# A change to a kernel

A Trainium2 kernel in raw Bass. Each change is traced through the code before it is run; then its result is given, and at the end why.

## The inputs

From the reference program:

~~~python
D_MODEL = 2048
BATCH = 1
SEQ = 256
DEPTH = 2
N_A = DEPTH // 2
N_B = DEPTH - N_A
SSM_WIDTH = D_MODEL
SSM_GROUP = 16
SSM_GROUPS = SSM_WIDTH // SSM_GROUP
SSM_STATE = 64
N_HEADS = 16
N_KV = 4
HPG = N_HEADS // N_KV
HEAD_DIM = D_MODEL // N_HEADS
ATT_WIDTH = N_HEADS * HEAD_DIM
N_BRANCH = 3
CMP_LEN = 32
CMP_STRIDE = 16
SEL_LEN = 64
SEL_TOPK = 16
WINDOW = 512
WIN_QBLOCK = 128
SEL_QCHUNK = 32
SEL_BONUS = 1e3
NEG = -1e30
EPS = 1e-6
DEPTH_2 = 1
GDN_HEADS = 8
GDN_HEAD_DIM = 128
GDN_WIDTH = GDN_HEADS * GDN_HEAD_DIM
GDN_CONV = 4
GDN_CHUNK = 64
MOBA_HEADS = 8
MOBA_HEAD_DIM = 128
MOBA_WIDTH = MOBA_HEADS * MOBA_HEAD_DIM
MOBA_BLOCK = 256
MOBA_TOPK = 3
MOBA_Q_CHUNK = 16
REL_BUCKETS = 32
REL_MAX_DIST = 2048
D_FF = ((8 * D_MODEL // 3 + 255) // 256) * 256
PROJ_SPLITS = (GDN_WIDTH,) * 4 + (GDN_HEADS,) * 2 + (MOBA_WIDTH,) * 3 + (D_MODEL,) * 2
D_PROJ = sum(PROJ_SPLITS)
RMS_EPS = 1e-6
NEG_INF = -1e30
_drawn_inputs = setup_inputs
def setup_inputs(seed=0):
    out = dict(first_inputs(seed))
    for name, value in second_inputs(seed + 1).items():
        if name != "x":
            out[name + "_2"] = value
    return out
def setup_inputs(seed=0):
    import zlib
    import numpy as np
    out = dict(_drawn_inputs(seed))
    spreads = {}
    factors = {'norm_g': 8.0,
     'mod_b': 8.0,
     'ssm_lam_re': 8.0,
     'ssm_b_glu': 8.0,
     'kv_norm_g': 8.0,
     'kv_mod_b': 8.0,
     'cmp_pe': 8.0,
     'cmp_b1': 8.0,
     'cmp_b2': 26.499,
     'q_norm_w_2': 6.084,
     'k_norm_w_2': 5.703}
    for name, (base, spread) in spreads.items():
        noise = np.random.default_rng([zlib.crc32(name.encode()), seed]).standard_normal(out[name].shape)
        drawn = base * np.exp(spread * noise) if base else spread * noise
        out[name] = __import__('jax').numpy.asarray(drawn.astype(out[name].dtype))
    for name, factor in factors.items():
        out[name] = (out[name] * factor).astype(out[name].dtype)
    return out
~~~

## The kernel

This version passes the check below. Parts that the changes do not touch are left out, as marked.

~~~python
import math
from contextlib import ExitStack
import numpy as np
import concourse.bass as bass
import concourse.mybir as mybir
F32 = mybir.dt.float32
ALU = mybir.AluOpType
ACT = mybir.ActivationFunctionType
AX_X = mybir.AxisListType.X
ds = bass.ds
P = 128
T = 256
TT = T // P
D = 2048
KD = D // P
QUARTER = KD // 4
RING = 4
SLOT_COLS = 256
SLOT = KD * SLOT_COLS
G, N, CG = 128, 64, 16
STILES = G * N // P
SBLOCKS = STILES // 4
HEADS, KV, HPG, DH = 16, 4, 4, 128
NCMP, CMP_LEN, CMP_STRIDE = 15, 32, 16
GH, CH = 8, 64
# ... lines 26 to 41 left out
for _name, _n in COLS:
    COL[_name] = (sum(n for _, n in COLS[:len(COL)]), _n)
NCOLS = sum(n for _, n in COLS)
CONSTS = [("ident", 128), ("causal", 256), ("cum", 128), ("same", 128), ("decay_neg", 128),
          ("strict", 64), ("cmp_neg", 30), ("cmp_one", 30), ("iota", 256)]
CON = {}
# ... lines 48 to 64 stand in the diff
LBASE = {n: sum(c for _, c in LATE[:k]) for k, (n, _) in enumerate(LATE)}
LCOUNT = dict(LATE)
LSLOTS = sum(c for _, c in LATE)
EARLY = sum(n for _, n in ORDER)
# ... lines 69 to 71 left out
SPLIT_INDEX = {x: m for m, x in enumerate(SPLITS)}
# ... lines 73 to 75 left out
def build(nc, t):
    ctx = ExitStack()
    with ctx:
        def sb(name, shape):
            return ctx.enter_context(nc.sbuf_tensor(name, shape, F32))
        def sem(name):
            return ctx.enter_context(nc.semaphore(name))
        ring = sb("ring", [P, RING, SLOT])
        xT = sb("xT", [P, KD, T])
        hT = sb("hT", [P, KD, T])
        arena = sb("arena", [P, 6 * 4096])
# ... lines 87 to 93 left out
        w_gate = sb("w_gate", [P, KD, 48])
        w_beta = sb("w_beta", [P, KD, 16])
# ... lines 96 to 100 left out
        mod = sb("mod", [P, 128])
        gain = sb("gain", [P, KD])
        rstd = sb("rstd", [P, T])
        small = sb("small", [P, 328])
        bank = [ctx.enter_context(nc.psum_tensor(f"bank{k}", [P, 512], F32)) for k in range(RING)]
        aux = ctx.enter_context(nc.psum_tensor("aux", [P, 2048], F32))
        def B(k, lo=0, n=4096):
            return arena[:, 4096 * k + lo:4096 * k + lo + n]
        def tiles(ap):
            return ap.rearrange("p (j n) -> p j n", n=T)
        def col(name, lo=0, n=None):
            o, m = COL[name]
            return cols[:, o + lo:o + lo + (m - lo if n is None else n)]
# ... lines 114 to 116 left out
        ident = cst("ident")
        def A(k, lo=0, n=512):
            return aux[:, 512 * k + lo:512 * k + lo + n]
# ... lines 120 to 123 left out
        SH0, SC0, GT0, KSH, KSC, SH1, SC1, GT1 = (mod[:, 16 * k:16 * k + 16] for k in range(8))
        cols_in = sem("cols_in")
        x_in = sem("x_in")
        x_again = sem("x_again")
        params_in = sem("params_in")
        weights_in = [sem(f"weights_in{k}") for k in range(RING)]
        products = sem("products")
        slot_free = [sem(f"slot_free{k}") for k in range(RING)]
        acc_ready = sem("acc_ready")
        acc_used = sem("acc_used")
        c_ready = sem("c_ready")
# ... lines 135 to 141 stand in the diff
        h_ready = sem("h_ready")
        x_ready = sem("x_ready")
        stored = sem("stored")
        def wait_free(eng, n, r):
            eng.wait_ge(slot_free[n % RING], r + n // RING + 1)
        def wait_landed(eng, n, r):
            eng.wait_ge(weights_in[n % RING], 16 * r + 16 * (n // RING + 1))
        def load(sp, n, r, src):
            dst, from_ = src
            wait_free(sp, n, r)
# ... lines 152 to 159 stand in the diff
                    for x, (n, r) in enumerate(mod_slots(name, i, p)):
                        load(sp, n, r, mod_src(i, 2 * PAIRS[name] + 2 * p + x))
# ... lines 162 to 167 left out
        def tiles_of(name, count=SLOT):
            view = t["t_" + name]
            def src(i, k):
                from_ = view[k:k + 1] if isinstance(i, int) and i == 0 else view[ds(4 * i + k, 1)]
                return (lambda slot: slot[:, 0:count]), from_.rearrange("o p n -> (o p) n")
            return src
        def steps(eng, name, body, count=None):
            count = DENSE[name] if count is None else count
            if count // 4 > 1:
                with eng.Fori(0, count // 4) as i:
                    for k in range(4):
                        body(i, k)
            else:
                for k in range(count - count % 4):
                    body(0, k)
            for k in range(count - count % 4, count):
                body(0, k)
# ... lines 185 to 190 stand in the diff
            wait_landed(pe, n, r)
            wait_free(pe, n, r)
            return n % RING
        def dense(pe, name, act, kd=KD, ready=None):
            def body(i, k):
                s = slot_ready(pe, name, i, k)
                w = ring[:, s, :].rearrange("p (j n) -> p j n", n=SLOT_COLS)
                for f in range(2):
                    for j in range(kd):
                        if ready and k == 0 and f == 0 and j % ready[2] == 0:
                            pe.wait_ge(ready[0], ready[1] + j // ready[2] + 1)
                        last = nc.tensor.matmul(bank[s][:, T * f:T * f + T], w[:, j, P * f:P * f + P], act[:, j, :],
                                                start=j == 0, stop=j == kd - 1)
                last.then_inc(products, 1)
            if name not in TURNS:
                steps(pe, name, body)
                return
            pairs = DENSE[name] // 2
            for m in range(DENSE[name]):
                body(m // 4, m % 4)
# ... lines 211 to 216 stand in the diff
            for f in range(2):
                for j in range(KD):
                    if ready and f == 0 and j % QUARTER == 0:
                        pe.wait_ge(ready[0], ready[1] + j // QUARTER + 1)
                    last = nc.tensor.matmul(bank[s][:, T * f:T * f + T], w[:, j, P * f:P * f + P], act[:, j, :],
                                            start=j == 0, stop=j == KD - 1)
            last.then_inc(products, 1)
        def dense_piece(s, act, first, count):
# ... lines 225 to 229 left out
            if first + count == 2 * KD:
                last.then_inc(products, 1)
        def dense_rows(pe, name, act):
            def body(i, k):
# ... lines 234 to 239 left out
                last.then_inc(products, 1)
# ... lines 241 to 244 left out
        def mod_pair(dve, name, i, k):
# ... lines 246 to 260 left out
            for s in (s0, s1):
                nc.vector.nop().then_inc(slot_free[s], 1)
        def mod_columns(pe, name, i, k):
            def column(x, f):
                at = 512 * MOD_BANK[name] + 4 * k + 2 * x + f
                return aux[:, slice(8 * i + at, 8 * i + at + 1) if isinstance(i, int) else ds(8 * i + at, 1)]
            pe.wait_ge(acc_ready, 2 * i + TURNS[name] + k + 1)
            for x in range(2):
                for f in range(2):
                    last = nc.tensor.matmul(column(x, f), ACC[name][:, k % 2, x, P * f:P * f + P], ones[:, 0:1],
                                            start=True, stop=True)
            last.then_inc(acc_used, 1)
# ... lines 273 to 280 left out
            nc.vector.tensor_tensor(mod[:, at:at + 16], A(MOD_BANK[name], 0, 16), col("mod_b", at, 16), ALU.add)
            dve.drain()
        def mod_rows(n, out):
            w = ring[:, n % RING, :].rearrange("p (j n) -> p j n", n=SLOT_COLS)
            for a in range(KD // 4):
                for q in range(4):
                    j = 4 * a + q
                    last = nc.tensor.matmul(out[32 * q:32 * q + 32, :], c_act[:, j:j + 1].to_broadcast([P, 32]), w[:, j, :],
                                            start=a == 0, stop=a == KD // 4 - 1)
            last.then_inc(rows_ready_m, 1)
        def mod_row_columns(stage, dst):
            for f in range(2):
                last = nc.tensor.matmul(dst[:, f:f + 1], stage[:, P * f:P * f + P], sel[:], start=True, stop=True)
            last.then_inc(cols_ready, 1)
# ... lines 295 to 302 left out
        def drain_to(act, name, dst, func=ACT.Copy, scale=1.0):
            def body(i, k):
                s = product_ready(act, name, i, k)
                at = slice(2 * k, 2 * k + 2) if isinstance(i, int) else ds(8 * i + 2 * k, 2)
                nc.scalar.activation(dst[:, at, :], bank[s][:].rearrange("p (f n) -> p f n", f=2), func,
                                     scale=scale).then_inc(slot_free[s], 1)
            steps(act, name, body)
        def wait_drained(eng, name):
            n = BASE[name] + COUNT[name] - 1
            eng.wait_ge(slot_free[n % RING], n // RING + 2)
# ... lines 313 to 341 left out
        SUMS = {"out": 1, "o": 2, "out2": 3}
# ... lines 343 to 403 left out
        GAINED = {"o": B(5), "out2": B(3)}
        gained_ready = sem("gained_ready")
        def pe_ahead(pe, name, w, out):
            x, ready = tiles(GAINED[name]), 8 * (SUMS[name] - 2)
# ... lines 408 to 472 left out
        def dve_rstd(dve, k):
            dve.wait_ge(std_ready, k + 1)
            nc.vector.reciprocal(rstd[:], rstd[:])
            dve.drain()
        def dve_modulated(dve, dst, g, scale, shift, r=None, signal=True):
# ... lines 478 to 539 left out
        def late_load(sp, name, k, count=SLOT):
# ... lines 541 to 546 left out
        def late_stream(sp, name, first=0, last=None):
# ... lines 548 to 556 left out
        def late_plain(pe, name, k, act, first=0, count=None, ready=None, rows=False):
# ... lines 558 to 575 left out
        def late_weights(name, k):
            n, half = LBASE[name] + k, late_half(name)
            return late_raw[n % LRING][:, 0:512 * half].rearrange("p (j a f n) -> p a f j n", a=2, f=2, n=P)
        def late_two_sums(name, k):
            m, half = SPLIT_INDEX[name, k], late_half(name)
# ... lines 581 to 591 left out
        def late_split(pe, name, k, x, t_all, halves, first=0, count=None):
            n, m, half = LBASE[name] + k, SPLIT_INDEX[name, k], late_half(name)
# ... lines 594 to 635 left out
        def dve_sums(dve, name, k, parts=(0, 1)):
# ... lines 637 to 639 left out
            if 0 in parts:
                if m == 0:
                    wait_early(dve, (EARLY + LRING) % RING)
# ... lines 643 to 657 left out
        def dve_join(dve, name, k, to):
            v, n, m = nc.vector, LBASE[name] + k, SPLIT_INDEX[name, k]
            one, two = late_bank(n)
            dst = to.rearrange("p f n -> p (f n)")
# ... lines 662 to 704 left out
        _flat = w_gate[:].rearrange("p j n -> p (j n)")
# ... lines 706 to 708 left out
                    E[:, 1024:2048].rearrange("p (j n) -> p j n", n=P)]
# ... lines 710 to 716 stand in the diff
                             (small[64:128, 0:64], t["log_step"][1:2, :].to_broadcast([64, 64]))):
                sp.dma_start(dst, src).then_inc(cols_in, 16)
            for dst, src in ((con[:, 0:NCON], t["con"]), (xT[:], t["xT"])):
                sp.dma_start(dst, src).then_inc(x_in, 16)
# ... lines 721 to 728 stand in the diff
                sp.dma_start(dst, src).then_inc(params_in, 16)
        def act_start(act):
            for k in range(RING):
                act.nop().then_inc(slot_free[k], 1)
            act.wait_ge(cols_in, 48)
            nc.scalar.activation(c_act[:], col("c"), ACT.Silu).then_inc(c_ready, 1)
        def dve_start(dve):
            nc.vector.memset(ones[:], 1.0)
            nc.vector.memset(eps[:], EPS)
            dve.wait_ge(x_in, 32)
# ... lines 739 to 800 stand in the diff
        dt, mag, turns, c_re, c_im = (small[:, 64 * k:64 * k + 64] for k in range(5))
# ... lines 802 to 810 left out
        bT_ready = sem("bT_ready")
        bT_kept = sem("bT_kept")
# ... lines 813 to 823 left out
        k0_ready = sem("k0_ready")
# ... lines 825 to 834 left out
        def dve_ssm_params(dve):
# ... lines 836 to 885 left out
            v.tensor_tensor(t4, t3, c_im, ALU.mult)
            v.tensor_tensor(t5, t2, c_re, ALU.mult)
            dve.drain()
            v.tensor_tensor(t6, t0, t1, ALU.subtract)
            v.tensor_tensor(t7, t4, t5, ALU.add)
# ... lines 891 to 897 stand in the diff
                v.tensor_tensor(g(re), g(x_re), bc(a_re, 2 * CG), ALU.mult)
# ... lines 899 to 904 stand in the diff
                dve.drain()
                v.tensor_tensor(im, im, tmp, ALU.add)
# ... lines 907 to 922 stand in the diff
                    at = slice(32 * (4 * b + k), 32 * (4 * b + k) + 32)
                    last = nc.tensor.matmul(A(2 + m, 32 * b, 32)[32 * k:32 * k + 32, :], BB[2 + m][:, at], c[:, at],
                                            start=True, stop=True)
            if b == SBLOCKS - 1:
# ... lines 927 to 933 stand in the diff
            dve.drain()
# ... lines 935 to 940 left out
        def act_trig(act, b):
# ... lines 942 to 950 left out
            nc.scalar.activation(COS[b % 2], COS[b % 2], ACT.Copy, scale=-2.0, bias=1.0).then_inc(trig_ready, 1)
# ... lines 952 to 959 left out
        def act_ssm(act):
            def finish(b):
                act.wait_ge(ysum_ready, b + 1)
                nc.scalar.activation(u_all[:, b, :], u_all[:, b, :], ACT.Gelu_apprx_tanh).then_inc(y_kept, 1)
            for b in range(SBLOCKS):
# ... lines 965 to 968 left out
                if b % 2:
                    i, k, n, m, row, turn = z_place(b)
# ... lines 971 to 978 stand in the diff
            nc.scalar.activation(B(1), B(1), ACT.Silu).then_inc(z_kept, 1)
        def pe_ssm(pe):
# ... lines 981 to 990 left out
            def outputs(b):
# ... lines 992 to 1000 left out
                for m, (c, z, r) in enumerate(((CA_RE, zc, 0), (CA_RE, zs, 1), (CA_IM, zs, 0), (CA_IM, zc, 1))):
                    for k in range(4):
                        rows, at = slice(32 * k, 32 * k + 32), 32 * (4 * b + k)
                        nc.tensor.matmul(y[rows, 1:P], c[:, at:at + 32], z[:, k, r, 0:P - 1], start=False, stop=m == 3)
                for m, (c, z, r) in enumerate(((C_RE, zc, 0), (C_RE, zs, 1), (C_IM, zs, 0), (C_IM, zc, 1))):
                    for k in range(4):
# ... lines 1007 to 1013 stand in the diff
                    outputs(b - 1)
                if b + 1 < SBLOCKS:
# ... lines 1016 to 1020 left out
                if b % 2 == 0:
                    if m:
                        old, old_turn = row_place(m - 1)
                        wait_free(pe, old + RING, old_turn)
# ... lines 1025 to 1029 left out
            wait_free(pe, row + RING, turn)
            mod_row_columns(rstd[:], z_rows[:, 256 + 14:256 + 16])
        def dve_turns(dve, b):
            dve.wait_ge(turns_ready, b + 1)
            nc.vector.tensor_scalar(ROUNDED, PH, ROUND, ROUND, ALU.add, ALU.subtract).then_inc(rounded, 1)
        def dve_ssm(dve):
# ... lines 1036 to 1040 left out
            v.nop().then_inc(bu_used, 1)
            dve_turns(dve, 1)
            for b in range(SBLOCKS):
# ... lines 1044 to 1048 left out
                dve.wait_ge(frac_ready, min(b + 2, SBLOCKS))
# ... lines 1050 to 1067 left out
                v.tensor_tensor(zc[:, :, 0, :], z[:, :, 0, :], co3, ALU.mult)
                v.scalar_tensor_tensor(zc[:, :, 1, :], z[:, :, 1, :], -1.0, co3, ALU.mult, ALU.mult)
# ... lines 1070 to 1076 stand in the diff
        def pool_ssm(pool):
            g = nc.gpsimd
            def turns_of(b):
# ... lines 1080 to 1086 left out
                g.tensor_tensor(PH, PH, ROUNDED, ALU.subtract).then_inc(frac_ready, 1)
            pool.wait_ge(angle_ready, 1)
            pool.wait_ge(x_in, 32)
            pool.wait_ge(h_ready, 4)
# ... lines 1091 to 1100 left out
        def act_glu(act):
            s_all = tiles(B(2))
            def body(i, k):
# ... lines 1104 to 1110 left out
                last.then_inc(slot_free[s], 1)
            steps(act, "glu", body)
        def dve_glu(dve):
            for s in range(DENSE["glu"]):
# ... lines 1115 to 1120 left out
                dve.wait_ge(slot_free[n % RING], r + n // RING + 2)
# ... lines 1122 to 1124 left out
        def pool_glu(pool):
            pool.wait_ge(y_kept, SBLOCKS)
# ... lines 1127 to 1138 left out
        vg = W[:, 1024:1536].rearrange("p (b t n) -> p b t n", b=2, t=TT)
        vcg = W[0:NCMP, 1536:1664]
# ... lines 1141 to 1147 stand in the diff
        vc_kept = sem("vc_kept")
        gates_ready = sem("gates_ready")
# ... lines 1150 to 1170 left out
        def act_kv(act):
            drain_to(act, "kv", tiles(B(4)))
            def body(i, k):
                s = product_ready(act, "kvrow", i, k)
                nc.scalar.copy(v_row[:, k // 2, :, SLOT_COLS * (k % 2):SLOT_COLS * (k % 2) + SLOT_COLS],
                               bank[s][:].rearrange("p (t n) -> p t n", t=TT)).then_inc(slot_free[s], 1)
            steps(act, "kvrow", body)
        def dve_cmp_in(dve):
            wait_drained(dve, "kv")
# ... lines 1180 to 1185 left out
        def pe_cmp(pe):
            pe.wait_ge(cmp_ready, 1)
            for k in range(2):
# ... lines 1189 to 1194 left out
                last.then_inc(products, 1)
# ... lines 1196 to 1201 left out
        def act_cmp(act):
            for k in range(2):
                s = product_ready(act, "cmp", 0, k)
                nc.scalar.activation(hid[:, k, :], bank[s][:, 0:60], ACT.Gelu_apprx_tanh,
                                     bias=col("cmp_b1", k, 1)).then_inc(hid_act, 1)
                act.wait_ge(hid_act, k + 1)
                act.nop().then_inc(slot_free[s], 1)
            act.wait_ge(cmp_out, 1)
            nc.scalar.activation(kcT, A(1, 0, 60), ACT.Identity, bias=col("cmp_b2", 0, 1)).then_inc(kc_kept, 1)
        def dve_cmp(dve):
            dve.wait_ge(cmp_out, 1)
            nc.vector.tensor_tensor(vcr.rearrange("p (h d) -> p h d", h=KV),
# ... lines 1214 to 1219 stand in the diff
                    last = nc.tensor.matmul(A(3, T, T)[32 * q:32 * q + 32, :], w_gate[:, k, first:first + 32], hT[:, k, :],
# ... lines 1221 to 1230 left out
        def act_gates_raw(act):
            act.wait_ge(gates_summed, 1)
            nc.scalar.copy(gate_rows, A(3, T, T)).then_inc(gates_raw, 1)
# ... lines 1234 to 1244 left out
        def dve_zc(dve):
            nc.vector.tensor_tensor(gate_fold, ident[:, 0:64], ident[:, 64:128], ALU.add).then_inc(folds_ready, 1)
# ... lines 1247 to 1709 left out
        def sp_solve(sp):
# ... lines 1711 to 1717 left out
            src = Ls.rearrange("h c j i -> (h c) (j i)")
            for c in range(4):
                dst = arena[:, 5 * 4096:6 * 4096]
                dst = bass.AP(tensor=dst.tensor, offset=dst[c:c + 1].offset, ap=[[dst.ap[0][0] * 4, 32], [1, 4096]])
# ... lines 1722 to 1837 left out
        def dve_scan(dve):
# ... lines 1839 to 1843 left out
            for h in range(GH):
                dve.wait_ge(h2_staged, h + 1)
                dve.wait_ge(rows_ready, h + 1)
                for f in range(TT):
                    r = slice(P * f, P * f + P)
                    v.tensor_scalar(kbg[:, r], A(0, P * f, P), scal[:, f:f + 1], None, ALU.mult)
                    for c in range(2):
                        half = slice(CH * c, CH * c + CH)
# ... lines 1852 to 1912 left out
        def dve_norms(dve):
# ... lines 1914 to 1922 left out
            for s in range(2):
# ... lines 1924 to 1930 left out
                v.scalar_tensor_tensor(r, r, (q_scaled, col("k_norm"))[s], aux[:], ALU.mult, ALU.mult).then_inc(norm_used, 1)
# ... lines 1932 to 1935 left out
            v.scalar_tensor_tensor(x, x, col("o_norm"), aux[:], ALU.mult, ALU.mult).then_inc(norm_used, 1)
# ... lines 1937 to 1949 left out
        rel_ready = sem("rel_ready")
# ... lines 1951 to 1959 stand in the diff
            sp.wait_ge(head_done, GH + 1)
# ... lines 1961 to 1967 left out
        def sp_bias(sp):
            sp.wait_ge(rel_out, 32)
            sp.wait_ge(norm_sums, 1)
            R = t["scratch_R"]
            sp.dma_start(B(2, 3072, 2 * P), t["flips"]).then_inc(bias_in, 16)
            for f, first, n in ((0, 0, P), (1, P, T)):
                src = bass.AP(tensor=R.tensor, offset=P - P * f, ap=[[1, P], [512, GH], [1, n]])
                sp.dma_start(bias[:, :, first:first + n], src).then_inc(bias_in, 16)
# ... lines 1976 to 1981 left out
        def act_bias(act):
            act.wait_ge(rel_ready, 1)
            nc.scalar.copy(by_dist[0], A(3, 0, T)[0:GH])
            nc.scalar.copy(by_dist[1], A(3, T, T)[0:GH]).then_inc(rel_kept, 1)
        def act_qkb(act):
            act.wait_ge(conv_ready, 6)
            for name, dst in (("qb", tiles(B(0, 0, 2048))), ("kb", tiles(B(0, 2048, 2048)))):
                for s in range(LCOUNT[name]):
                    late_drain(act, name, s, two_tiles(dst, s))
            for s in range(LCOUNT["vb"]):
                if s == 3:
                    act_bias(act)
                late_drain(act, "vb", s, vb_row[:, :, SLOT_COLS * s:SLOT_COLS * s + SLOT_COLS])
# ... lines 1995 to 2004 left out
        def act_moba(act):
            for u, (g, f) in enumerate(MB):
# ... lines 2007 to 2010 left out
                nc.scalar.copy(mPT[:, 0:512 * (f + 1)], aux[:, 1024:1024 + 512 * (f + 1)]).then_inc(pT_kept, 1)
# ... lines 2012 to 2113 left out
        HALF = KD // 2
        PAIRED = KF // 2
        CHUNKS = [(0, HALF), (HALF, HALF), (2 * HALF, PAIRED - 2 * HALF)]
# ... lines 2117 to 2142 left out
        def weights(n, half=HALF):
            return ffn_slot[n % FRING][:, 0:4 * half * P].rearrange("p (j a f n) -> p a f j n", a=2, f=2, n=P)
        def sums(n, half=HALF):
            return [x[:, 0:half * P].rearrange("p (j n) -> p j n", n=P) for x in combo[n % 2]]
        def sp_ffn(sp):
            def load(n, from_, half=HALF):
                sp.dma_start(ffn_slot[n % FRING][:, 0:4 * half * P], from_).then_inc(f_in[n % FRING], 16)
# ... lines 2150 to 2160 left out
            with sp.Fori(0, LOOPS_DOWN) as i:
                for r in range(6):
                    first, half = CHUNKS[r % 3]
# ... lines 2164 to 2166 left out
        def pe_products(n, pair, half, x, halves, begins=True, ends=True):
# ... lines 2168 to 2178 left out
        def pe_ffn(pe):
# ... lines 2180 to 2193 left out
            with pe.Fori(0, LOOPS_DOWN) as i:
                for r in range(6):
                    m, c = r // 3, r % 3
                    first, half = CHUNKS[c]
# ... lines 2198 to 2222 left out
        def dve_combos(dve, n, landed, used, half=HALF):
# ... lines 2224 to 2307 left out
        @block.sync
# ... lines 2309 to 2319 stand in the diff
            stream(sp, "kvrow", tiles_of("kvrow"))
            stream(sp, "cmp", tiles_of("cmp"))
            stream_mixed(sp, "q", tiles_of("q"), mod_tiles)
# ... lines 2323 to 2339 left out
            for q in range(4):
                at = slice(QUARTER * q, QUARTER * q + QUARTER)
                sp.wait_ge(x_ready, 1 + 3 * 8 + QUARTER // 2 * (q + 1))
                sp.dma_start(t["out"][:, at, :], xT[:, at, :]).then_inc(stored, 16)
            sp.wait_ge(stored, 16 * 4)
        @block.tensor
# ... lines 2346 to 2352 stand in the diff
            pe_residual(pe, "out", tiles(B(2)), (glu_ready, 0, 2))
            dense(pe, "kv", tiles(B(0)), ready=(h_ready, 4, QUARTER))
            dense_rows(pe, "kvrow", tiles(B(0)))
            pe_cmp(pe)
            dense(pe, "q", hT, ready=(h_ready, 8, QUARTER))
# ... lines 2358 to 2364 left out
            for s in range(LCOUNT["gdn"]):
# ... lines 2366 to 2369 left out
                if s == AHEAD - 1:
                    pe.wait_ge(h_ready, 16)
# ... lines 2372 to 2420 left out
        def _(act):
            act_start(act)
# ... lines 2423 to 2430 stand in the diff
            act_kv(act)
            act_cmp(act)
            drain_to(act, "q", q_all, ACT.Copy, SCALE)
# ... lines 2434 to 2479 left out
        def _(pool):
# ... lines 2481 to 2486 left out
        def _(dve):
            dve_start(dve)
# ... lines 2489 to 2503 stand in the diff
            dve_cmp(dve)
# ... lines 2505 to 2507 left out
            nc.vector.tensor_tensor(gain[:], col("final_g"), col("mix_g"), ALU.mult)
# ... lines 2509 to 2561 left out
def ring_tiles(x, w_qg, w_in, kv):
    def cut(w):
        return w.reshape(-1, P, w.shape[1] // SLOT_COLS, SLOT_COLS).transpose(2, 1, 0, 3).reshape(w.shape[1] // SLOT_COLS, P, -1)
    def part(w, first, name):
        return cut(w[:, first:first + SLOT_COLS * (COUNT | LCOUNT)[name]])
    z_first = D + 48
# ... lines 2568 to 2574 stand in the diff
        "q": cut(w_qg[:, 0:D]), "zc": part(w_qg, z_first, "zc"),
        "zs": zs.reshape(2, 4, 2, P, SLOT).swapaxes(0, 1).reshape(16, P, SLOT),
        "o": cut(x["nsa_w_o"][0]), "gdn": part(w_in, 0, "gdn"), "za": part(w_in, 3072, "za"),
        "qb": part(w_in, 4112, "qb"), "kb": part(w_in, 4112 + D // 2, "kb"), "vb": part(w_in, 6160, "vb"),
        "ga": part(w_in, 7184, "ga"), "gb": part(w_in, 9232, "gb"), "gb2": part(w_in, 9232 + D // 2, "gb2"),
# ... lines 2580 to 2583 left out
def lay_out(x):
# ... lines 2585 to 2602 left out
    kv = x["w_kv"].reshape(D, 6, 512)[:, [0, 1, 2, 4, 3, 5]].reshape(D, 3072)
# ... lines 2604 to 2622 left out
    out |= {"t_" + n: w for n, w in ring_tiles(x, w_qg, w_in, kv).items()}
# ... lines 2624 to 2639 left out
~~~

## The check

Each version is built for the chip and then run in the instruction-level simulator with its race detector on. The run must end, and the outputs must be finite and agree with the reference within bounds. A version can fail by a data race, a semaphore race, a deadlock, NaN or inf, wrong values, a read of memory that it has not written, or a refusal by the build. The simulator fills memory that was never written with NaN and refuses most reads of bytes that still belong to an earlier tile.

## Change 1, to the kernel above

~~~diff
--- before.py
+++ after.py
@@ -48,17 +48,18 @@
 for _name, _n in CONSTS:
     CON[_name] = (sum(n for _, n in CONSTS[:len(CON)]), _n)
 NCON = sum(n for _, n in CONSTS)
-ORDER = [("mod0", 16), ("u", 16), ("z", 16), ("glu", 16), ("out", 16), ("kv", 16), ("kvrow", 4),
+ORDER = [("mod0", 20), ("u", 8), ("z", 16), ("glu", 16), ("out", 16), ("kv", 16), ("kvrow", 4),
          ("cmp", 2), ("q", 16)]
 BASE = {}
 for _name, _n in ORDER:
     BASE[_name] = sum(n for _, n in ORDER[:len(BASE)])
 COUNT = dict(ORDER)
 MIXED = ("u", "z", "glu", "out", "kv", "q")
-DENSE = {n: 0 if n == "mod0" else c // 2 if n in MIXED else c for n, c in ORDER}
+DENSE = {n: 0 if n == "mod0" else 8 if n == "u" else c // 2 if n in MIXED else c for n, c in ORDER}
 PBASE = {n: sum(DENSE[m] for m, _ in ORDER[:k]) for k, (n, _) in enumerate(ORDER)}
 PAIRS = {"mod0": 0} | {n: 8 + 4 * k for k, n in enumerate(MIXED)}
 ROWS = ("mod0", "z")
+MOD0 = 16
 LATE = [("zc", 8), ("zs", 16), ("o", 8), ("gdn", 12), ("za", 4), ("qb", 4), ("kb", 4), ("vb", 4),
         ("ga", 8), ("gb", 4), ("gb2", 4), ("bra", 8), ("brb", 8), ("out2", 8)]
 LRING = 3
@@ -135,7 +136,6 @@
         sel_ready = sem("sel_ready")
         rows_ready_m = sem("rows_ready_m")
         cols_ready = sem("cols_ready")
-        mod_ready = sem("mod_ready")
         sq_ready = sem("sq_ready")
         ms_ready = sem("ms_ready")
         std_ready = sem("std_ready")
@@ -152,8 +152,39 @@
             sp.dma_start(dst(ring[:, n % RING, :]), from_).then_inc(weights_in[n % RING], 16)
         def stream(sp, name, src):
             steps(sp, name, lambda i, k: load(sp, BASE[name] + k, i, src(i, k)), COUNT[name])
-        def stream_mod0(sp, src):
-            steps(sp, "mod0", lambda i, k: load(sp, BASE["mod0"] + k, i, src(i, k)), COUNT["mod0"])
+        def mod0_slot(m):
+            q, x = m // QUARTER, m % QUARTER
+            return 5 * q + x, 8 * (x // 2) + 2 * q + x % 2
+        def whole(name, k):
+            return (lambda slot: slot[:, 0:SLOT]), t["t_" + name][k]
+        def stream_mod0(sp):
+            for q in range(4):
+                for m in range(QUARTER * q, QUARTER * q + QUARTER):
+                    n, tile = mod0_slot(m)
+                    load(sp, n, 0, whole("mod", tile))
+                load(sp, 5 * q + 4, 0, whole("uk", q))
+        U_ROOMS = [arena[:, 4096:8192], xT[:].rearrange("p j n -> p (j n)")]
+        u_in = [sem(f"u_in{q}") for q in range(2)]
+        u_drained = sem("u_drained")
+        def sp_u_rest(sp):
+            def dense_load(m):
+                if m == 0:
+                    sp.wait_ge(k0_ready, 1)
+                elif m == 1:
+                    sp.wait_ge(h_ready, 4)
+                else:
+                    sp.wait_ge(products, 4 + m - 1)
+                sp.dma_start(U_ROOMS[m % 2], t["t_u"][m]).then_inc(u_in[m % 2], 16)
+            def pair_load(p):
+                for x, (n, r) in enumerate(mod_slots("u", p // 2, p % 2)):
+                    load(sp, n, r, whole("mod", 2 * PAIRS["u"] + 2 * p + x))
+            dense_load(0)
+            pair_load(0)
+            dense_load(1)
+            pair_load(1)
+            for p in (2, 3):
+                dense_load(p)
+                pair_load(p)
         def stream_mixed(sp, name, src, mod_src):
             with sp.Fori(0, COUNT[name] // 8) as i:
                 def rows(p):
@@ -185,6 +216,8 @@
         def place(name, i, k):
             return (BASE[name] + 4 * (k // 2) + 3 * (k % 2), 2 * i) if name in MIXED else (BASE[name] + k, i)
         def mod_slots(name, i, k):
+            if name == "u":
+                return [(BASE[name] + 2 * k + x, i) for x in range(2)]
             return [(BASE[name] + 4 * k + (2 - x if name == "q" else 1 + x), 2 * i) for x in range(2)]
         def slot_ready(pe, name, i, k):
             n, r = place(name, i, k)
@@ -211,6 +244,43 @@
                 if m % 2 == 0 and m:
                     mod_columns(pe, name, (m // 2 - 1) // 2, (m // 2 - 1) % 2)
             mod_columns(pe, name, (pairs - 1) // 2, (pairs - 1) % 2)
+        def pe_u_slice(pe, q):
+            n = 5 * q + 4
+            wait_landed(pe, n, 0)
+            pe.wait_ge(h_ready, q + 1)
+            w = ring[:, n % RING, :].rearrange("p (j n) -> p j n", j=QUARTER)
+            for o in range(8):
+                for j in range(QUARTER):
+                    last = nc.tensor.matmul(bank[o // 2][:, T * (o % 2):T * (o % 2) + T], w[:, j, P * o:P * o + P],
+                                            hT[:, QUARTER * q + j, :], start=q == 0 and j == 0 and o % 2 == 0,
+                                            stop=q == 3 and j == QUARTER - 1 and o % 2 == 1)
+                if q == 3 and o % 2:
+                    last.then_inc(products, 1)
+                elif q < 3 and o == 7:
+                    last.then_inc(slot_free[n % RING], 1)
+                if q in TURNED:
+                    pe_transposed(pe, 8 * TURNED.index(q) + o)
+        def pe_u_rest(pe):
+            for m in range(4):
+                pe.wait_ge(u_in[m % 2], 16 * (m // 2 + 1))
+                pe.wait_ge(u_drained, m + 1)
+                w = U_ROOMS[m % 2].rearrange("p (j n) -> p j n", n=SLOT_COLS)
+                for f in range(2):
+                    for j in range(KD):
+                        last = nc.tensor.matmul(bank[m][:, T * f:T * f + T], w[:, j, P * f:P * f + P], hT[:, j, :],
+                                                start=j == 0, stop=j == KD - 1)
+                last.then_inc(products, 1)
+                if m:
+                    mod_columns(pe, "u", (m - 1) // 2, (m - 1) % 2)
+            mod_columns(pe, "u", 1, 1)
+        def act_u(act, first):
+            for m in range(first, first + 4):
+                act.wait_ge(products, m + 1)
+                if m == 3:
+                    act.nop().then_inc(slot_free[(BASE["u"] - 1) % RING], 1)
+                act.wait_ge(params_in, 16 * N_PARAMS)
+                nc.scalar.activation(u_all[:, 2 * m:2 * m + 2, :], bank[m % 4][:].rearrange("p (f n) -> p f n", f=2),
+                                     ACT.Copy).then_inc(u_drained, 1)
         def dense_slot(pe, name, i, k, act, ready=None):
             s = slot_ready(pe, name, i, k)
             w = ring[:, s, :].rearrange("p (j n) -> p j n", n=SLOT_COLS)
@@ -710,7 +780,7 @@
         bra_halves = four(hT[:].rearrange("p j n -> p (j n)")[:, 0:2048], 4)
         brb_halves = four(hT[:].rearrange("p j n -> p (j n)")[:, 2048:4096], 4)
         ZC_H, O_H, H_H, H_H3, BRA_H, BRB_H, OUT2_H = range(1, 8)
-        N_PARAMS = 5
+        N_PARAMS = 4
         def sp_start(sp):
             for dst, src in ((cols[:], t["cols"]),
                              (small[0:64, 0:64], t["log_step"][0:1, :].to_broadcast([64, 64])),
@@ -721,8 +791,7 @@
             for dst, name in ((RAW_RE, "b_re"), (RAW_IM, "b_im"), (C_RE, "ssm_c_re"), (C_IM, "ssm_c_im")):
                 sp.dma_start(dst, t[name]).then_inc(ssm_in, 16)
         def sp_params(sp):
-            for dst, src in ((w_gate[:].rearrange("p j n -> p (j n)"), t["w_gate"]),
-                             (w_beta[:].rearrange("p j n -> p (j n)"), t["w_beta"]),
+            for dst, src in ((w_beta[:].rearrange("p j n -> p (j n)"), t["w_beta"]),
                              (cmp_w2[:], t["cmp_w2"].rearrange("k a b -> a k b")),
                              (cmp_b2r, t["cmp_b2v"].to_broadcast([NCMP, P])),
                              (gdn_rows[:], t["gdn_rows"].to_broadcast([P, 16]))):
@@ -739,62 +808,61 @@
             nc.vector.reduce_sum(sel[:], ident.rearrange("p (a b) -> p a b", b=32)[:, :, 0], AX_X).then_inc(sel_ready, 1)
             dve.drain().then_inc(x_ready, 1)
         ROW_STAGE = [W[:, SLOT_COLS * k:SLOT_COLS * k + SLOT_COLS] for k in range(2)]
-        FIRST_TURNED = 8
+        TURNED = (1, 2)
+        MOD_ROWS = A(1, T, T)
         def pe_mod0(pe):
             pe.nop().then_inc(acc_used, 2)
             pe.wait_ge(c_ready, 1)
             pe.wait_ge(sel_ready, 1)
-            for n in range(COUNT["mod0"]):
-                if n > 1:
-                    wait_free(pe, n + RING - 2, 0)
-                wait_landed(pe, n, 0)
-                mod_rows(n, bank[n % 2][:, 0:SLOT_COLS])
-                if n:
-                    wait_free(pe, n + RING - 1, 0)
-                    mod_row_columns(ROW_STAGE[(n - 1) % 2], A(1, 2 * n - 2, 2))
-                if n >= FIRST_TURNED:
-                    for b in range(2):
-                        pe_transposed(pe, 2 * (n - FIRST_TURNED) + b)
-            wait_free(pe, n + RING, 0)
-            mod_row_columns(ROW_STAGE[n % 2], A(1, 2 * n, 2))
+            def columns(m):
+                n, tile = mod0_slot(m)
+                wait_free(pe, n + RING, 0)
+                mod_row_columns(ROW_STAGE[m % 2], A(1, 2 * tile, 2))
+            for q in range(4):
+                for m in range(QUARTER * q, QUARTER * q + QUARTER):
+                    n, _ = mod0_slot(m)
+                    wait_landed(pe, n, 0)
+                    mod_rows(n, MOD_ROWS)
+                    columns(m)
+                pe_u_slice(pe, q)
             pe.wait_ge(bT_kept, SBLOCKS)
         def act_mod0(act):
-            for n in range(COUNT["mod0"]):
-                if n > 1:
-                    act.wait_ge(cols_ready, n - 1)
-                act.wait_ge(rows_ready_m, n + 1)
-                nc.scalar.copy(ROW_STAGE[n % 2], bank[n % 2][:, 0:SLOT_COLS]).then_inc(slot_free[n % RING], 1)
-                if n >= FIRST_TURNED:
-                    for b in range(2):
-                        act_transposed(act, 2 * (n - FIRST_TURNED) + b)
-        def dve_mod0_bias(dve):
-            dve.wait_ge(cols_ready, COUNT["mod0"])
-            nc.vector.tensor_tensor(mod[:, 0:32], A(1, 0, 32), col("mod_b", 0, 32), ALU.add)
-            dve.drain()
-        def dve_norm0(dve):
-            nc.vector.scalar_tensor_tensor(gain[:], SC0, 1.0, col("norm_g", 0, 16), ALU.add, ALU.mult)
+            for q in range(4):
+                for m in range(QUARTER * q, QUARTER * q + QUARTER):
+                    if m > 1:
+                        act.wait_ge(cols_ready, m - 1)
+                    act.wait_ge(rows_ready_m, m + 1)
+                    nc.scalar.copy(ROW_STAGE[m % 2], MOD_ROWS).then_inc(slot_free[mod0_slot(m)[0] % RING], 1)
+                if q in TURNED:
+                    for b in range(8):
+                        act_transposed(act, 8 * TURNED.index(q) + b)
+        def dve_norm0(dve, q):
+            first = QUARTER * q
+            at = slice(first, first + QUARTER)
+            dve.wait_ge(cols_ready, QUARTER * q + QUARTER)
+            nc.vector.tensor_tensor(SH0[:, at], A(1, first, QUARTER), col("mod_b", first, QUARTER), ALU.add)
+            nc.vector.tensor_tensor(SC0[:, at], A(1, 16 + first, QUARTER), col("mod_b", 16 + first, QUARTER), ALU.add)
+            dve.drain()
+            nc.vector.scalar_tensor_tensor(gain[:, at], SC0[:, at], 1.0, col("norm_g", first, QUARTER), ALU.add, ALU.mult)
             x4 = xT[:].rearrange("p j (c s) -> p j s c", s=2)
             h4 = hT[:].rearrange("p j (s c) -> p j s c", s=2)
             r4 = rstd[:].rearrange("p (o c s) -> p o s c", o=1, s=2).to_broadcast([P, QUARTER, 2, P])
-            for q in range(4):
-                at = slice(QUARTER * q, QUARTER * q + QUARTER)
-                nc.vector.tensor_tensor(h4[:, at], x4[:, at], r4, ALU.mult)
-                dve.drain()
-                for j in range(QUARTER * q, QUARTER * q + QUARTER):
-                    last = nc.vector.tensor_scalar(hT[:, j, :], hT[:, j, :], gain[:, j:j + 1], SH0[:, j:j + 1],
-                                                   ALU.mult, ALU.add)
-                last.then_inc(h_ready, 1)
+            nc.vector.tensor_tensor(h4[:, at], x4[:, at], r4, ALU.mult)
+            dve.drain()
+            for j in range(first, first + QUARTER):
+                last = nc.vector.tensor_scalar(hT[:, j, :], hT[:, j, :], gain[:, j:j + 1], SH0[:, j:j + 1],
+                                               ALU.mult, ALU.add)
+            last.then_inc(h_ready, 1)
             dve.drain()
         u_all, z_all = tiles(B(0)), tiles(B(1))
-        hflat = hT[:].rearrange("p j n -> p (j n)")
         xflat = xT[:].rearrange("p j n -> p (j n)")
-        RAW_RE, RAW_IM = hflat[:, 0:2048], hflat[:, 2048:4096]
+        RAW_RE, RAW_IM = B(3, 0, 2048), B(3, 2048, 2048)
         BB = [arena[:, 2048 * k:2048 * k + 2048] for k in range(4)]
         BT = arena[:, 2 * 4096:4 * 4096].rearrange("p (b n) -> p b n", n=512)
         C_RE, C_IM, CA_RE, CA_IM = (arena[:, 4 * 4096 + 2048 * k:4 * 4096 + 2048 * k + 2048] for k in range(4))
         Z = [xflat[:, 1024 * k:1024 * k + 1024] for k in range(2)]
         MS, ZC = xflat[:, 2048:3072], xflat[:, 3072:4096]
-        ROUNDED = MS[:, 0:512]
+        ROUNDED = w_gate[:].rearrange("p j n -> p (j n)")[:, 0:512]
         ZS, K0, PH = E[:, 0:1024], E[:, 1024:1536], E[:, 1536:2048]
         NSIN = [W[:, 1024 * k:1024 * k + 512] for k in range(2)]
         COS = [W[:, 1024 * k + 512:1024 * k + 1024] for k in range(2)]
@@ -891,7 +959,7 @@
             dve.drain()
         def dve_ssm_matrices(dve):
             v = nc.vector
-            def scaled(re, im, x_re, x_im, a_re, a_im):
+            def scaled(re, im, x_re, x_im, a_re, a_im, between=None):
                 def g(x):
                     return x.rearrange("p (a n) -> p a n", n=2 * CG)
                 tmp = E[:]
@@ -899,6 +967,8 @@
                 v.tensor_tensor(g(tmp), g(x_im), bc(a_im, 2 * CG), ALU.mult)
                 v.tensor_tensor(g(im), g(x_im), bc(a_re, 2 * CG), ALU.mult)
                 dve.drain()
+                if between:
+                    between()
                 v.tensor_tensor(re, re, tmp, ALU.subtract)
                 dve.drain()
                 v.tensor_tensor(g(tmp), g(x_re), bc(a_im, 2 * CG), ALU.mult)
@@ -907,16 +977,17 @@
                 dve.drain()
             dve.wait_ge(ssm_in, 64)
             scaled(BB[0], BB[1], RAW_RE, RAW_IM, t6, t7)
-            scaled(BB[2], BB[3], RAW_RE, RAW_IM, c_re, c_im)
+            dve_rstd(dve, 0)
+            scaled(BB[2], BB[3], RAW_RE, RAW_IM, c_re, c_im, lambda: dve_norm0(dve, 0))
             v.nop().then_inc(bb_ready, 1)
             scaled(CA_RE, CA_IM, C_RE, C_IM, t3, t2)
         def pe_transposed(pe, b):
             pe.wait_ge(bb_ready, 1)
-            if b > 1:
-                pe.wait_ge(bT_kept, b - 1)
+            if b:
+                pe.wait_ge(bT_kept, b)
             at = slice(P * b, P * b + P)
             for m in range(4):
-                last = nc.tensor.transpose(bank[2 + b % 2][:, P * m:P * m + P], BB[m][:, at], ident)
+                last = nc.tensor.transpose(A(0, P * m, P), BB[m][:, at], ident)
             last.then_inc(bT_ready, 1)
             for m, c in ((0, C_RE), (1, C_IM)):
                 for k in range(4):
@@ -927,7 +998,7 @@
                 last.then_inc(k0_ready, 1)
         def act_transposed(act, b):
             act.wait_ge(bT_ready, b + 1)
-            nc.scalar.copy(BT[:, b, :], bank[2 + b % 2][:]).then_inc(bT_kept, 1)
+            nc.scalar.copy(BT[:, b, :], A(0)).then_inc(bT_kept, 1)
         def dve_k0(dve):
             dve.wait_ge(k0_ready, 1)
             nc.vector.tensor_copy(K0, A(2))
@@ -971,8 +1042,8 @@
                     s = product_ready(act, "z", i, k)
                     nc.scalar.copy(z_all[:, 2 * m:2 * m + 2, :],
                                    bank[s][:].rearrange("p (f n) -> p f n", f=2)).then_inc(slot_free[s], 1)
-                    act.wait_ge(rows_ready_m, COUNT["mod0"] + m + 1)
-                    act.wait_ge(cols_ready, COUNT["mod0"] + m)
+                    act.wait_ge(rows_ready_m, MOD0 + m + 1)
+                    act.wait_ge(cols_ready, MOD0 + m)
                     nc.scalar.copy(rstd[:], z_rows[:, 0:SLOT_COLS]).then_inc(slot_free[row % RING], 1)
             finish(SBLOCKS - 1)
             act.drain()
@@ -1007,7 +1078,7 @@
                         rows, at = slice(32 * k, 32 * k + 32), 32 * (4 * b + k)
                         last = nc.tensor.matmul(y[rows, P:2 * P], c[:, at:at + 32], z[:, k, r, :], start=m == 0, stop=m == 3)
                 last.then_inc(y_ready, 1)
-            wait_drained(pe, "u")
+            pe.wait_ge(u_drained, 8)
             inputs(0)
             for b in range(SBLOCKS):
                 if b:
@@ -1070,7 +1141,7 @@
                 dve.drain().then_inc(turned, 1)
             finish(SBLOCKS - 1)
         def dve_z_bias(dve):
-            dve.wait_ge(cols_ready, COUNT["mod0"] + 8)
+            dve.wait_ge(cols_ready, MOD0 + 8)
             at = 4 * PAIRS["z"]
             nc.vector.tensor_tensor(mod[:, at:at + 16], z_rows[:, 256:272], col("mod_b", at, 16), ALU.add)
             dve.drain()
@@ -1141,7 +1212,6 @@
         SS, PP, PT = B(5, 1024, 1024), B(5, 2048, 1024), B(5, 3072, 1024)
         mx, rc = small[:, 96:100], small[:, 100:104]
         cmp_ready = sem("cmp_ready")
-        hid_ready = sem("hid_ready")
         hid_act = sem("hid_act")
         cmp_out = sem("cmp_out")
         kc_kept = sem("kc_kept")
@@ -1214,6 +1284,7 @@
                                     A(2)[0:NCMP].rearrange("p (h d) -> p h d", h=KV),
                                     rep(cmp_b2r, KV), ALU.add).then_inc(vc_kept, 1)
         def pe_gates(pe):
+            pe.wait_ge(x_again, 32)
             for j in range(KD // 2):
                 for q in range(4):
                     k, first = j + KD // 2 * (q // 2), 16 * (q % 2)
@@ -1951,9 +2022,7 @@
         rel_kept = sem("rel_kept")
         rel_out = sem("rel_out")
         bias_in = sem("bias_in")
-        bias_ready = sem("bias_ready")
         qkb_ready = sem("qkb_ready")
-        yb_ready = sem("yb_ready")
         mix_ready = sem("mix_ready")
         mSS, mPP, mPT = W[:, 0:1024], W[:, 1024:2048], E[:, 0:1024]
         def sp_rel(sp):
@@ -2309,11 +2378,13 @@
         def _(sp):
             sp_start(sp)
             mod_tiles = tiles_of("mod")
-            stream_mod0(sp, mod_tiles)
+            stream_mod0(sp)
             sp_params(sp)
-            for name in ("u", "z", "glu"):
+            sp_u_rest(sp)
+            for name in ("z", "glu"):
                 stream_mixed(sp, name, tiles_of(name), mod_tiles)
             sp.wait_ge(y_kept, SBLOCKS)
+            sp.dma_start(w_gate[:].rearrange("p j n -> p (j n)"), t["w_gate"]).then_inc(x_again, 16)
             sp.dma_start(xT[:], t["xT"]).then_inc(x_again, 16)
             for name in ("out", "kv"):
                 stream_mixed(sp, name, tiles_of(name), mod_tiles)
@@ -2346,7 +2417,7 @@
         def _(pe):
             pe_mean_square(pe, B(2))
             pe_mod0(pe)
-            dense(pe, "u", hT, ready=(h_ready, 0, QUARTER))
+            pe_u_rest(pe)
             pe_ssm(pe)
             pe.wait_ge(y_kept, SBLOCKS)
             dense(pe, "glu", u_all)
@@ -2423,8 +2494,9 @@
             act_ssm_params(act)
             act_mean_square(act, B(2))
             act_mod0(act)
+            act_u(act, 0)
             act_trig(act, 0)
-            drain_to(act, "u", u_all)
+            act_u(act, 4)
             act_ssm(act)
             act_glu(act)
             act_residual(act, "out", tiles(B(3)), 1)
@@ -2489,15 +2561,15 @@
             dve_ssm_params(dve)
             dve.wait_ge(c_ready, 1)
             dve_ssm_matrices(dve)
-            dve_rstd(dve, 0)
+            for q in (1, 2):
+                dve_norm0(dve, q)
             dve_k0(dve)
-            dve_mod0_bias(dve)
-            dve_norm0(dve)
+            dve_norm0(dve, 3)
             dve_turns(dve, 0)
             dve_mods(dve, "u")
             dve_ssm(dve)
             dve_glu(dve)
-            dve.wait_ge(x_again, 16)
+            dve.wait_ge(x_again, 32)
             dve_residual(dve, "out", tiles(B(3)), GT0)
             dve_norm1(dve)
             dve_cmp_in(dve)
@@ -2568,7 +2640,8 @@
     zs = cut(w_qg[:, z_first + D:z_first + 3 * D])
     return {
         "mod": cut(np.concatenate([x["mod_w"][0], x["kv_mod_w"], x["mod_w"][1]], 1)),
-        "u": cut(x["ssm_w_in"][0][:, 0:D]), "z": cut(x["ssm_w_in"][0][:, D:2 * D]),
+        "uk": x["ssm_w_in"][0][:, 0:D // 2].reshape(4, 4, P, D // 2).transpose(0, 2, 1, 3).reshape(4, P, -1),
+        "u": cut(x["ssm_w_in"][0][:, D // 2:D]), "z": cut(x["ssm_w_in"][0][:, D:2 * D]),
         "glu": cut(x["ssm_w_glu"][0]), "out": cut(x["ssm_w_out"][0]),
         "kv": cut(kv[:, 0:D]), "kvrow": part(kv, D, "kvrow"),
         "cmp": x["cmp_w1"].reshape(2, CMP_LEN, P, P).transpose(0, 2, 1, 3).reshape(2, P, -1),
~~~

### Trace

**Step 1. The diff in order.**
- ORDER, DENSE, MOD0: mod0 has 20 slots, u has 8; DENSE["u"] stays 8.
- `mod_ready` goes.
- SP: `mod0_slot`, `whole`, `stream_mod0`, `U_ROOMS` (B(1) and xT), `u_in`, `u_drained`, `sp_u_rest`.
- `mod_slots` gets a u form.
- `pe_u_slice` (bank 0..3), `pe_u_rest`, `act_u`.
- N_PARAMS 5 to 4; `w_gate` leaves `sp_params`.
- mod0: rows now in A(1,T,T), TURNED = (1, 2), norm0 cut into quarters; RAW in B(3); ROUNDED in w_gate.
- `scaled` gets `between`; transposes go to A(0).
- MOD0 in the row and column counts; `u_drained` replaces a wait in `pe_ssm`.
- `hid_ready`, `bias_ready`, `yb_ready` go.
- x_again rises to 32, with a wait in `pe_gates`.
- Main blocks reordered; host layouts "uk" and "u".

**Step 2. Ring counts through mod0.** Load n waits `slot_free[n%4]` >= n//4+1. n=0 needs 1, given by `act_start`. Slots 0..3 are released by the ACT copy, and slot 4 (first u slice, ring slot 0) by PE at `q < 3 and o == 7`. n=8 on ring slot 0 then needs 3: start, n=0, n=4. n=9 (second slice) frees slot 1 and n=14 frees slot 2. n=19 has no PE release, since q=3 increments products instead; `act_u` at m==3 gives `slot_free[(28-8-1)%4]` = slot 3, after products >= 4. All slots then stand at 6. `columns` waits `wait_free(n + 4)`, i.e. n//4+2, reached only by the release of n, because load n+4 is itself gated on it. No other increment can meet it.

**Step 3. Ring counts through u.** BASE["u"]=20. Pair 0 uses n=20,21 with r=0, needing 6; pair 1 uses 22,23. Pairs 2 and 3 use r=1, needing 7, after DVE's release of pairs 0 and 1. At the end every slot is at 8. BASE["z"]=28 needs 28//4+1 = 8. The landed counts follow: 5 per slot in mod0, 2 in u, and z waits 16*8. Bases stay multiples of 4. The bodies of `mod_pair` and `dve_mods` are left out, so whether they count from DENSE (8, unchanged) or COUNT (16 to 8) cannot be read.

**Step 4. Modulation tiles.** m=0..3 give tiles 0,1,8,9; m=6 (q=1, x=2) gives 10; m=15 gives 15. Columns at 2*tile are 0..3 and 16..19 for q=0, and 12..15 and 28..31 for q=3. `dve_norm0(q)` reads A(1,4q,4) and A(1,16+4q,4) after cols_ready >= 4q+4. These match.

**Step 5. Does bank A(1) collide?** PE writes rows in columns 256..511 and results in 0..31 of one bank; ACT copies the rows, DVE reads the columns. `mod_rows(m)` to ACT is by rows_ready_m; ACT to `columns(m)` by slot_free. DVE's reads come after cols_ready 4q+4, and PE's next A(1) write is behind `pe_u_slice`'s h_ready >= q+1, incremented by a DVE op issued after a drain following those reads. ACT cannot read in that window either, as it waits for the next rows. `start` in `mod_rows` clears only has_written bits, and the PSUM page of the Trainium skill says data stays, so earlier columns survive. The PSUM home of the mean square is left out; a clash with the first `mod_rows` cannot be judged.

**Step 6. Open accumulation over four slices.** For o even, j=0, q=0, start clears the whole bank. Would the odd half accumulate stale data? Its bits are clear after that start, so its first write overwrites and later ones add. For o=0, slices q=0..3 add 16 products; no further start touches banks 0..3, since rows went to A(1) and transposes to A(0). Weight view: [4,4,P,1024] transposed to (q,P,j,n), 4096 columns = SLOT; `P*o` selects channel block o. The drain puts bank m in blocks 2m, 2m+1. Products: 4 in slice 3 plus 4 in the rest, 8 in all, so PBASE stands.

**Step 7. Transposes in one bank.** Transpose b waits bT_kept >= b, so transpose 1 writes A(0) only after ACT's copy 0; 16 blocks over q=1,2. The transposes' first touch of A(0) follows h_ready 2, hence rstd. K0 sums go to A(2), A(3); DVE reads them after k0_ready, and PE then works on A(1), banks 0..3 and later mod columns, gated by acc_ready from DVE after its K0 reads.

**Step 8. Does DVE's new order lock?** DVE enters `between` and waits cols_ready 4; PE reaches that without bb_ready, since `columns(3)` comes before any `pe_transposed`. Then bb_ready, CA, norm 1 (cols_ready 8, before slice 1), norm 2 (12), `dve_k0`. K0 ends in slice 2, which needs h_ready 3, already given by norm 2. Norm 3 needs cols_ready 16, after that. ACT's `act_trig(0)` needs frac_ready, behind pool's h_ready 4 and `dve_turns(0)`, both met before DVE waits on u mods. PE's m=0 needs u_drained 1, from `act_u(0)`, ahead of trig. No cycle. `between` sits after a drain and leaves E and BB alone; gain, mod and h each have a drain before their readers.

**Step 9. RAW in B(3).** BT blocks 8..15 cover B(3). Both RAW readers finish in `scaled` with a drain before bb_ready; transposes and ACT copies follow. The parameter vectors t3, t2 do not sit there.

**Step 10. Dense rooms.** Room 0, B(1), held BB[2], BB[3]; the load waits k0_ready, on PE's last BB read, and matmuls complete in order. Room 1, xT, waits h_ready 4; norm 3's xT read is drained first. Load 2 waits products 5 (m=0 done), load 3 products 6 (m=1 done). u_in[0] reaches 16 and then 32, with the second DMA issued after PE passed the first wait. Bank m is rewritten after u_drained m+1. z_all overwrites B(1) only after z products, behind `pe_u_rest`. Z, MS and ZC share xT: could DVE or pool write them early? ROUNDED was the early one and now lies in w_gate (768 columns, 512 used). DVE's `dve_ssm` begins with a nop on `bu_used`, a semaphore for the banks that PE fills after u_drained 8. Pool's middle lines are left out.

**Step 11. w_gate and x_again.** The w_gate load is issued after y_kept 16; ROUNDED's last reader leads by frac_ready to trig, z and y. Two DMAs give 32, and both printed waits ask 32. params_in: four DMAs, N_PARAMS 4. SP issues them before `sp_u_rest`, so ACT's wait is served. Other x_again waits, and uses of the removed semaphores, are not printed.

**Step 12. Weighing.** No printed line gives a fault. The riskiest new access is the DMA into xT while U_ROOMS[1] is read by PE until m=3: closed on entry by `sp.wait_ge(h_ready, 4)` and on reuse by `products` 6. Remaining doubt lies in unseen counts of `dve_mods`, pool writes and the mean square bank. The forecast is a pass.

Verdict before the run: it passes the check (chance of passing: 77 in 100).

### Result

The version passed the check. It also gave the right result on a Trainium2 chip.

## Why change 1 passed

A near version failed with a data race:

~~~text
PsumBankConflict: PSUM bank conflict (core 0): Activation READ(aux) and the earlier PE WRITE(aux) both use PSUM bank 5, partitions 0-31, and nothing orders them: the earlier instruction is PE instruction #50 and engine Activation is only synchronized with PE instructions through #48.
Prior Instruction I-963 :  PE Matmult out=[dt.float32@aux_set+513:[[2048, 128], [1, 1]]] in=[dt.float32@sel_set:[[1, 128], [1, 1]], dt.float32@W_set+128:[[2048, 128], [1, 128]]] start_tensor_calc=True stop_tensor_calc=True tile_size=(128, 128) tile_position=(0, 0)  update:S[cols_ready]++1
[cut]
~~~

From that version to this one (the hunks that bear on the fault; 2 others are left out):

~~~diff
--- before.py
+++ after.py
@@ -817,16 +822,9 @@
                 for m in range(QUARTER * q, QUARTER * q + QUARTER):
                     n, _ = mod0_slot(m)
-                    if m:
-                        wait_free(pe, mod0_slot(m - 1)[0] + RING, 0)
                     wait_landed(pe, n, 0)
                     mod_rows(n, MOD_ROWS)
-                    if m % QUARTER:
-                        columns(m - 1)
-                columns(m)
-                if q in TURNED:
-                    for b in range(8):
-                        pe_transposed(pe, 8 * TURNED.index(q) + b)
+                    columns(m)
                 pe_u_slice(pe, q)
-            pe.wait_ge(bT_kept, 2 * SBLOCKS)
+            pe.wait_ge(bT_kept, SBLOCKS)
         def act_mod0(act):
             for q in range(4):
@@ -986,11 +984,10 @@
         def pe_transposed(pe, b):
             pe.wait_ge(bb_ready, 1)
+            if b:
+                pe.wait_ge(bT_kept, b)
             at = slice(P * b, P * b + P)
-            for half in range(2):
-                if b:
-                    pe.wait_ge(bT_kept, 2 * b + half - 1)
-                for m in range(2):
-                    last = nc.tensor.transpose(A(0, T * half + P * m, P), BB[2 * half + m][:, at], ident)
-                last.then_inc(bT_ready, 1)
+            for m in range(4):
+                last = nc.tensor.transpose(A(0, P * m, P), BB[m][:, at], ident)
+            last.then_inc(bT_ready, 1)
             for m, c in ((0, C_RE), (1, C_IM)):
                 for k in range(4):
@@ -1001,7 +998,6 @@
                 last.then_inc(k0_ready, 1)
         def act_transposed(act, b):
-            for half in range(2):
-                act.wait_ge(bT_ready, 2 * b + half + 1)
-                nc.scalar.copy(BT[:, b, T * half:T * half + T], A(0, T * half, T)).then_inc(bT_kept, 1)
+            act.wait_ge(bT_ready, b + 1)
+            nc.scalar.copy(BT[:, b, :], A(0)).then_inc(bT_kept, 1)
         def dve_k0(dve):
             dve.wait_ge(k0_ready, 1)
@@ -2384,6 +2380,6 @@
             mod_tiles = tiles_of("mod")
             stream_mod0(sp)
+            sp_params(sp)
             sp_u_rest(sp)
-            sp_params(sp)
             for name in ("z", "glu"):
                 stream_mixed(sp, name, tiles_of(name), mod_tiles)
~~~

The tightest place is PSUM bank 5. It holds `MOD_ROWS`, which ACT copies, and the columns that PE writes. `columns(m)` directly follows `mod_rows(n, MOD_ROWS)`. Inside it, `wait_free(pe, n + RING, 0)` asks for the release that ACT's copy of the same rows makes, so PE writes no column while ACT reads. The next rows follow those columns on PE, and `rows_ready_m` orders the next copy behind both.

The near version ran `columns(m - 1)` after `mod_rows` for m. Its wait covered only the previous copy, while the new `rows_ready_m` had already let ACT start reading. The message shows this: the PE write is I-963 at `aux_set+513`, fed from `W_set+128`, which is the second column of `columns(0)`. The ACT read is likely the copy for m=1, ordered only through #48. The columns differ, but the message and the PSUM page both count by bank and 32-partition quadrant, not by column, and the page says such overlaps are errors on trn2.

The half-bank transposes had the same shape in `A(0)`: `2 * b + half - 1` let PE write one half while ACT copied the other. With `sp_params` after `sp_u_rest`, load 2 would wait for products that need `u_drained`, which waits for `params_in`: a deadlock. Both are read from the code, not run.

The trace in hindsight. The forecast was right. Step 5 decided it: with `columns(m)` directly behind `mod_rows` for m, "ACT to columns(m) by slot_free" covers the copy of the current rows, where the near version's wait covered only the previous copy. Step 7 closes the transposes with `bT_kept` >= b, and step 11 closes the place of `sp_params`. One remark in step 3 is false: "Bases stay multiples of 4" does not hold for q, whose base is 20 + 8 + 4 * 16 + 4 + 2 = 98. It was 102 before, so it keeps its ring slot, as every base after u does by moving down four, and nothing breaks. The ring counts (6 after mod0, 8 after u), the tiles and the product thresholds 5 and 6 recount correctly. Step 12 ranked the `xT` DMA above the bank 5 sharing, where the near version actually broke. Steps 3, 5, 10 and 11 left doubts on unprinted lines: the `dve_mods` counts, the mean square's bank, pool's writes and other `x_again` waits. Step 9's remark on t3 and t2 and step 10's on `bu_used` are inferences of the same kind. The pass shows no fault from these.

To carry over. When a change puts a staging area and its results in one PSUM bank, or pipelines halves of a bank, check that each PE write waits for the other engine's current read of that bank, not the previous one, even where the columns are disjoint.
